# A change to a kernel

A Trainium2 kernel in raw Bass. Each change is traced through the code before it is run; then its result is given, and at the end why.

## The inputs

From the reference program:

~~~python
D_MODEL = 1024
BATCH = 1
SEQ = 1024
DEPTH = 1
DEC_BATCH = 8
DEC_SEQ = 1
PAST_LEN = 4096
PAGE_SIZE = 128
N_GROUPS = 4
W_GRP = D_MODEL // N_GROUPS
HEAD_DIM = 64
H_A = W_GRP // HEAD_DIM
H_C = W_GRP // HEAD_DIM
H_M = 4
HEAD_DIM_M = W_GRP // H_M
G_B = 4
GB_DIM = W_GRP // G_B
CHUNK = 128
QBLK = 128
C_PAIRS = ((128, 1), (512, 4), (2048, 16))
C_WIN = 2048
N_MEM = 256
N_BUCKETS = 32
MAX_DIST = 2048
CONV_W = 3
D_FF = ((8 * D_MODEL // 3 + 127) // 128) * 128
FORGET_BIAS_MEAN = 2.0
EPS = 1e-6
NEG = -1e30
PROJ_WIDTHS = (W_GRP, W_GRP, W_GRP, H_A, W_GRP, W_GRP, W_GRP, W_GRP, W_GRP, W_GRP)
D_IN = sum(PROJ_WIDTHS)
kernel_name = 'hybrid_fox_sgu_dilated_mem_decoder_step'
_drawn_inputs = setup_inputs
def setup_inputs(seed: int = 0) -> dict:
    key = jax.random.key(seed)
    ks = iter(jax.random.split(key, 40))
    def nrm(shape, scale=1.0):
        return scale * jax.random.normal(next(ks), shape, jnp.float32)
    n_pages = PAST_LEN // PAGE_SIZE
    n_used = DEC_BATCH * n_pages
    n_pool = n_used + (n_used + 3) // 4
    cw = min(C_WIN, PAST_LEN)
    page_table = jax.random.permutation(next(ks), n_pool)[:n_used].reshape(DEC_BATCH, n_pages).astype(jnp.int32)
    return {
        'x_prompt': nrm((BATCH, SEQ, D_MODEL)),
        'x_sample': nrm((DEC_BATCH, DEC_SEQ, D_MODEL)),
        'mem_prompt': nrm((BATCH, N_MEM, D_MODEL)),
        'cache_a_k': nrm((DEPTH, n_pool, PAGE_SIZE, H_A, HEAD_DIM)),
        'cache_a_v': nrm((DEPTH, n_pool, PAGE_SIZE, H_A, HEAD_DIM)),
        'cache_a_logf': jax.nn.log_sigmoid(FORGET_BIAS_MEAN + nrm((DEPTH, n_pool, PAGE_SIZE, H_A))),
        'cache_c_k': nrm((DEPTH, DEC_BATCH, cw, H_C, HEAD_DIM)),
        'cache_c_v': nrm((DEPTH, DEC_BATCH, cw, H_C, HEAD_DIM)),
        'cache_mem_k': nrm((DEPTH, DEC_BATCH, N_MEM, H_M, HEAD_DIM_M)),
        'cache_mem_v': nrm((DEPTH, DEC_BATCH, N_MEM, H_M, HEAD_DIM_M)),
        'state_ffn_conv': nrm((DEPTH, DEC_BATCH, CONV_W - 1, 2 * D_FF)),
        'page_table': page_table,
        'norm_mix': 1.0 + nrm((DEPTH, D_MODEL), 0.02),
        'w_in': nrm((DEPTH, D_MODEL, D_IN), D_MODEL ** -0.5),
        'b_forget': FORGET_BIAS_MEAN + nrm((DEPTH, H_A), 0.5),
        'qk_gain': 1.0 + nrm((DEPTH, 6, HEAD_DIM), 0.02),
        'w_spatial': nrm((DEPTH, G_B, CHUNK, CHUNK), CHUNK ** -0.5),
        'b_spatial': 1.0 + nrm((DEPTH, G_B, CHUNK), 0.1),
        'rel_bias': nrm((N_BUCKETS, H_C), 0.1),
        'norm_mem': 1.0 + nrm((DEPTH, D_MODEL), 0.02),
        'w_mem_kv': nrm((DEPTH, D_MODEL, 2 * W_GRP), D_MODEL ** -0.5),
        'norm_out': 1.0 + nrm((DEPTH, D_MODEL), 0.02),
        'w_out': nrm((DEPTH, D_MODEL, D_MODEL), D_MODEL ** -0.5),
        'norm_ffn': 1.0 + nrm((DEPTH, D_MODEL), 0.02),
        'w_up': nrm((DEPTH, D_MODEL, 2 * D_FF), D_MODEL ** -0.5),
        'conv_w': nrm((DEPTH, CONV_W, 2 * D_FF), CONV_W ** -0.5),
        'conv_b': nrm((DEPTH, 2 * D_FF), 0.02),
        'w_down': nrm((DEPTH, D_FF, D_MODEL), D_FF ** -0.5),
    }
def setup_inputs(seed=0):
    import zlib
    import numpy as np
    out = dict(_drawn_inputs(seed))
    spreads = {}
    factors = {'norm_mix': 2.825,
     'norm_mem': 2.837,
     'norm_out': 3.573,
     'norm_ffn': 2.936,
     'conv_b': 5.106}
    for name, (base, spread) in spreads.items():
        noise = np.random.default_rng([zlib.crc32(name.encode()), seed]).standard_normal(out[name].shape)
        drawn = base * np.exp(spread * noise) if base else spread * noise
        out[name] = jnp.asarray(drawn.astype(out[name].dtype))
    for name, factor in factors.items():
        out[name] = (out[name] * factor).astype(out[name].dtype)
    return out
~~~

## The kernel

This version passes the check below. Parts that the changes do not touch are left out, as marked.

~~~python
import math
import numpy as np
import concourse.bass as bass
from concourse import mybir
from concourse.alu_op_type import AluOpType as ALU
from contextlib import ExitStack
P = 128
DM, SEQ, NSAMP, NMEM = 1024, 1024, 8, 256
COLS = NSAMP + SEQ
KC = DM // P
NT = SEQ // P
WG, HD, NH = 256, 64, 4
# ... lines 13 to 21 left out
BLK = [(0, 512), (512, 260), (772, 512), (1284, 512), (1796, 512)]
# ... lines 23 to 29 left out
def branches_at(d):
    return sum(((d % dil) == 0) & (d <= win) for win, dil in BR)
def samp_dist():
    return [np.arange(128, 0, -1), 4 * np.arange(128, 32, -1), 16 * np.arange(128, 32, -1)]
def host_constants():
# ... lines 35 to 43 left out
    rs = np.ones((P, 4, NT)); rs[:, :, 0] = 0.0
# ... lines 45 to 71 left out
def build(nc, t):
# ... lines 73 to 77 left out
    with ctx:
# ... lines 79 to 112 left out
        qst, o = at("qst", [P, 2, NT, P], f32, hoff); kst, o = at("kst", [P, 2, NT, P], f32, o)
        qst0 = at("qst0", [P, NT, P], f32, u10_0)[0]
        kst0 = at("kst0", [P, NT, P], f32, 224416)[0]
        qhl, o = at("qhl", [P, 2, SEQ], f32r, o); khh, o = at("khh", [P, 2, SEQ], f32r, o)
        q1c, o = at("q1c", [HD + 2, 2, SEQ], f32r, o); klc, o = at("klc", [HD + 2, 2, SEQ], f32r, o)
        vring, o = at("vring", [P, 4, 4, WG], f32, o)
# ... lines 119 to 121 left out
        NW = 12
        whi, o = at("whi", [P, NW, 512], f32r, o); wlo, o = at("wlo", [P, NW, 512], f32r, o)
        wst, o = at("wst", [P, 4, 512], f32, o)
# ... lines 125 to 130 left out
        crow, o = at("crow", [4 * NT, 3, P], f32r, o)
        pidx, o = at("pidx", [P, 2], i32, o)
        pidx_end = o
        prep = R + 2 * NW * 2048 + 4 * 2048
# ... lines 135 to 139 left out
        sqt1 = at("sqt1", [P, 516], f32, R + 2 * NW * 2048 + 12 * 2048)[0]
        clm = at("clm", [4, NR], f32, R + 8 * 2048)[0]
        rtab = at("rtab", [4, NR], f32, R + (NW + 8) * 2048)[0]
        relb = at("relb", [32, NH], f32, R + (NW + 8) * 2048 + 4608)[0]
        o2 = R
        oN, o2 = at("oN", [P, NT, DM], f32, o2)
        att0 = o2
        mkd, o2 = at("mkd", [P, NSET, WG], f32, o2)
        vst, o2 = at("vst", [P, 2, NT, 2, HD + 1], f32, o2)
# ... lines 149 to 154 left out
        pts, o2 = at("pts", [P, 2, NT, P], f32, o2)
# ... lines 156 to 220 left out
        def S(name):
            if name not in sems:
                sems[name] = ctx.enter_context(nc.semaphore(name))
            return sems[name]
        units = [(b, tt) for b in range(5) for tt in ["S"] + list(range(NT))] + [(5, 0), (5, 1)]
# ... lines 226 to 232 left out
        WID = [w for _, w in BLK] + [512]
# ... lines 234 to 260 left out
        def chunk_turns():
            turns = {u: [] for u in range(-1, NU)}
            for b in range(1, 6):
                for kc in range(KC):
                    turns[UI[(b - 1, kc if kc < 4 else 7)]].append((b, kc))
            return turns
        CT = chunk_turns()
        CT_load = {u: [b * KC + kc + 4 for b, kc in CT[u] if b * KC + kc + 4 < 6 * KC] for u in range(NU)}
# ... lines 269 to 276 left out
        for u_ in range(NU):
            acc_ += k_room[u_]
            while n_ < NKP and acc_ * NKP >= (n_ + 1) * sum(k_room.values()) * 0.999:
                K_AT[u_].append(n_)
# ... lines 281 to 284 left out
        vpool = t["cache_a_v"].rearrange("o n p h e -> (o n) p (h e)")
        lfpool = t["cache_a_logf"].rearrange("o n p h -> (o n) (p h)")
        o_ka = t["o_ka"]; o_va = t["o_va"]; o_kc = t["o_kc"]; o_vc = t["o_vc"]; o_mk = t["o_mk"]; o_mv = t["o_mv"]
        def load_pages(sp, pool, seq, group, slot, pages=range(4), dst=ring, sem="ring_ld"):
            for j in pages:
                page = sp.value_load(ptab[0:1, bass.ds(seq * PAGES + (group * 4 + j), 1)], min_val=0, max_val=NPOOL - 1)
                sp.dma_start(dst[:, slot, j, :], pool[bass.ds(page, 1)].rearrange("o p c -> p (o c)"))\
                    .then_inc(S(f"{sem}{slot}"), 16)
# ... lines 293 to 301 left out
        cm = [(DIL, c, b0) for b0 in (0, 4) for c in range(3)] + [(MEMG, c, b0) for b0 in (0, 4) for c in range(2)]
        NCM = len(cm)
        def cm_load(sp, dst, i, sem, key):
            g, c, b0 = cm[i]
            if g == DIL:
                src = ck_rows(t["cache_c_" + key], c, b0)
                n = CROWS[c]
            else:
                src = t["cache_mem_" + key][0, b0:b0 + 4, c * P:(c + 1) * P].rearrange("b r h e -> r b (h e)")
                n = P
            sp.dma_start(dst[0:n], src).then_inc(sem, 16)
        HEADS = [(ATT, hh) for hh in range(NH)] + [(MEMG, hh) for hh in range(NH)] + [(DIL, hh) for hh in range(NH)]
        STEPS = len(HEADS) * NT
        DORD = [4, 5, 6, 7, 0, 1, 2, 3]
        XT = [7, 6, 5, 4, 3, 2, 1, 0, "S"]
        SX = {0: 0, 2: 1, 3: 2, 1: 3}
        OCOL = {ATT: 0, DIL: WG, MEMG: 3 * WG}
        PREP_AT = {4: "q0", 5: "k0", 6: "q1", 7: "k1"}
        def two(H):
            return HEADS[H][0] != MEMG
        def nblk(g):
            return NT - g % NT if two(g // NT) else 2
        def qtile(g):
            return NT - 1 - g % NT if two(g // NT) else g % NT
        big_to = [0]
        for g_ in range(STEPS):
            big_to.append(big_to[-1] + (nblk(g_) > 4))
        prep_list = [(H, p) for H in range(len(HEADS)) for p in ("q0", "k0", "q1", "k1") if p != "k1" or two(H)]
# ... lines 330 to 337 stand in the diff
            V_AT.setdefault(g_, []).append(k_)
        def vset(k):
            if k < NVA:
                return k // 8, k % 8 == 0, k % 8 == 7
            i = k - NVA
            ends = (3, 6, 8, 10)
# ... lines 344 to 357 stand in the diff
                SET_END[v_step[k_]] = SET_END.get(v_step[k_], []) + [(vset(k_)[0], k_)]
        CMK_AT = {38 + i: i for i in range(6)}
        CMK_AT.update({50 + i: 6 + i for i in range(4)})
        block = ctx.enter_context(nc.Block())
        @block.sync
        def _(sp):
            sp.dma_start(prm_a[:, :], t["prm"][:, 0:PR["gain"][1]]).then_inc(S("prm_ld"), 16)
            def w_load(q):
                b, kc = divmod(q, KC)
                src = t["w_in"][0, kc * P:(kc + 1) * P, BLK[b][0]:BLK[b][0] + WID[b]] if b < 5 else \
                    t["w_mem"][0, kc * P:(kc + 1) * P, :]
                if q >= 4:
                    sp.wait_ge(S("w_split"), q - 3)
                sp.dma_start(wst[:, q % 4, 0:WID[b]], src).then_inc(S(f"w_ld{q % 4}"), 16)
            def x_load(i):
                if i < 16:
                    src, w = t["xT"][:, i % 8, (i // 8) * 516:(i // 8) * 516 + 516], 516
                else:
                    src, w = t["memT"][:, i - 16, :], NMEM
                if 7 <= i < 16:
                    sp.wait_ge(S("x_split"), i - 6)
                    sp.wait_ge(S("x_sq"), i - 6)
                elif i >= 18:
                    sp.wait_ge(S("x_split"), i - 1)
                sp.dma_start(xslot(i)[:, 0:w], src).then_inc(xsem(i), 16)
            for kc in range(KC):
                x_load(kc)
                w_load(kc)
            for i in range(8, 16):
                x_load(i)
            sp.wait_ge(S("rtab"), 3)
            sp.dma_start(scr_r[4:8, :], rtab[:, :]).then_inc(S("rdram"), 16)
            sp.dma_start(scr_r[0:4, :], t["cmask"]).then_inc(S("rdram"), 16)
            for q in range(KC, KC + 4):
                w_load(q)
            def outputs(k):
                b, tt = k
                n = prompt_no[k]
                z = zo[:, n % 4, :]
                r = slice(tt * P, (tt + 1) * P)
                so = S(f"zo_out{n % 4}")
                if b == 2:
                    sp.wait_ge(S("ob_ready"), tt + 1)
                    sp.dma_start(scr_b[r, :], ob[:, tt % 2, :]).then_inc(S(f"ob_out{tt % 2}"), 16)
                    return
                if b in NORM:
                    sp.wait_ge(S("zo_dve"), NI[k] + 1)
                if b in COPY:
                    sp.wait_ge(S("act_z"), UI[k] + 1)
                dst = {0: (scr_q[0], o_ka), 1: (o_va,), 3: (scr_q[1], o_kc), 4: (o_vc, scr_q[2]), 5: (o_mk, o_mv)}[b]
                for i, d in enumerate(dst):
                    sp.dma_start(d[r, :], z[:, i * WG:(i + 1) * WG]).then_inc(so, 16)
            def pair(x, hp):
                return x[:, hp * P:(hp + 1) * P].rearrange("(t p) c -> p t c", p=P)
            def qk_load(hp):
                grp, par = HEADS[2 * hp][0], hp % 2
                nk = 2 if grp == MEMG else NT
                qd, kd = (qst0, kst0) if hp == 0 else (qst[:, par], kst[:, par])
                sp.dma_start(qd[:, :, :], pair(scr_q[grp], hp % 2)).then_inc(S(f"qk_ld{par}"), 16)
                sp.dma_start(kd[:, 0:nk, :], pair((o_ka, o_kc, o_mk)[grp], hp % 2)).then_inc(S(f"qk_ld{par}"), 16)
            for u, k in enumerate(units):
                b, tt = k
                for q in CT_load[u]:
                    w_load(q)
                if k == (0, 3):
                    sp.wait_ge(S("lft_pe"), 10)
                    for x in range(2):
                        sp.dma_start(mrow[x][:, :], t["mem"][x * P:(x + 1) * P]).then_inc(S(f"mrow_ld{x}"), 16)
                if k == (0, 5):
                    sp.wait_ge(S("const_ld"), 80)
                    sp.wait_ge(S("x_split"), 16)
                    sp.wait_ge(S("x_sq"), 16)
                    for s4 in range(4):
                        load_pages(sp, kpool, 0, s4, s4)
                if k == (1, 0):
                    sp.wait_ge(S("rdram"), 32)
                if b == 1 and tt != "S" and tt < 5:
                    row = tt + 3 if tt else 0
                    src = scr_r[row:row + 1, :]
                    sp.dma_start(scr_t[tt], bass.AP(src.tensor, src.offset, [[0, P], [1, NR]])).then_inc(S("toe_dram"), 16)
                if b == 4 and tt != "S" and tt >= 2 and tt < 6:
                    for i in (2 * (tt - 2), 2 * (tt - 2) + 1):
                        x_load(16 + i)
                for n in K_AT[u]:
                    if 4 <= n + 3 < NKP:
                        sp.wait_ge(S("k_used"), n)
                        load_pages(sp, kpool, (n + 3) // 8, (n + 3) % 8, (n + 3) % 4, (0, 1))
                if k == (2, 2):
                    for s4 in range(4):
                        uses = [m for m in prompt_no if prompt_no[m] % 4 == s4 and m[0] == 0]
                        sp.wait_ge(S(f"zo_out{s4}"), 16 * sum(n_out[m[0]] for m in uses))
                    sp.wait_ge(S("x_stat"), 2)
                    sp.wait_ge(S("lft_pe"), 10)
                    qk_load(0)
                if u >= 2 and units[u - 2][1] != "S":
                    outputs(units[u - 2])
                if k == (0, 4):
                    sp.wait_ge(S("zs_norm"), 1)
                    sp.dma_start(scr_qs[0], zs[:, 0:WG]).then_inc(S("qs_dram"), 16)
                    sp.wait_ge(S("qs_dram"), 16)
                    sp.dma_start(qb[:, :, :], bass.AP(scr_qs.tensor, scr_qs[0].offset, [[0, P], [1, 8 * WG]]))\
                        .then_inc(S("qb_ld"), 16)
                if k == (3, 0):
                    sp.wait_ge(S("crow"), 3)
                    for half, parts in ((0, (0, 1)), (1, (2, 2))):
                        for i, part in enumerate(parts):
                            sp.dma_start(scr_c[4 * half:4 * half + 4, i].rearrange("h (t p) -> h t p", p=P), crow[:, part, :].bitcast(f32))\
                                .then_inc(S("crow_dram"), 16)
                    sp.dma_start(t["o_lf"], lf[:, :]).then_inc(S("out"), 16)
            outputs(units[NU - 2])
            def v_load(hp):
                grp, par = HEADS[2 * hp][0], hp % 2
                nk = 2 if grp == MEMG else NT
# ... lines 471 to 479 left out
            def k_load(n):
                sp.wait_ge(S("k_used"), n - 3)
                if n < NKA:
                    load_pages(sp, kpool, n // 8, n % 8, n % 4)
                else:
                    cm_load(sp, ring[:, n % 4], n - NKA, S(f"ring_ld{n % 4}"), "k")
            sp.wait_ge(S("z_done"), NU)
            sp.wait_ge(S("crow_dram"), 64)
            c_rows(0)
            v_load(0)
            sp.wait_ge(S("toe_dram"), 80)
            sp.wait_ge(S("zo_out0"), 16 * sum(n_out[m[0]] for m in prompt_no if prompt_no[m] % 4 == 0 and m[0] != 2))
            toe_load(toeA[:, :], 0, "toeA_ld")
            for n in range(NKP, NKP + 3):
                k_load(n)
            c_rows(1)
            outputs(units[NU - 1])
            qk_load(1)
            v_load(1)
            sp.dma_start(oN[:, :, 2 * WG:3 * WG], scr_b.rearrange("(t p) c -> p t c", p=P)).then_inc(S("ob_ld"), 16)
            sp.wait_ge(S("zs_norm"), 3)
            sp.dma_start(scr_qs[1], zs[:, BLK[3][0]:BLK[3][0] + WG]).then_inc(S("qs_dram"), 16)
            sp.dma_start(scr_qs[2], zs[:, BLK[4][0] + WG:BLK[4][0] + 2 * WG]).then_inc(S("qs_dram"), 16)
            sp.dma_start(t["o_zs"], zs[:, :]).then_inc(S("out"), 16)
            for s4 in range(4):
                uses = [k for k in prompt_no if prompt_no[k] % 4 == s4]
                sp.wait_ge(S(f"zo_out{s4}"), 16 * sum(0 if k[0] == 2 else n_out[k[0]] for k in uses))
            for g in range(STEPS):
                H, s = divmod(g, NT)
                hp = H // 2
# ... lines 510 to 517 stand in the diff
                if H >= 3 and H % 2 == 1 and s == 0 and hp + 1 < 6:
                    sp.wait_ge(S("p_tp"), PN[(H, "k1" if two(H) else "q1")])
                    qk_load(hp + 1)
                if H >= 2 and H % 2 == 0 and s == 3 and hp + 1 < 6:
                    sp.wait_ge(S("s_pv"), 8 * H)
                    v_load(hp + 1)
                if g == 18:
                    sp.wait_ge(S("k_used"), NKA)
                    sp.wait_ge(S("qs_dram"), 48)
                    sp.dma_start(qb[:, :, :], bass.AP(scr_qs.tensor, scr_qs[1].offset, [[0, P], [1, 8 * WG]])).then_inc(S("qb_ld"), 16)
                if 38 <= g < 45:
                    k_load(NKA + 3 + g - 38)
                if g == 46:
                    sp.wait_ge(S("k_used"), NKA + 6)
                    sp.dma_start(qb[:, :, :], bass.AP(scr_qs.tensor, scr_qs[2].offset, [[0, P], [1, 8 * WG]])).then_inc(S("qb_ld"), 16)
                if g == 47:
                    for hh in range(2):
                        toe_load(toeC[:, hh, :], 1 + hh, f"toeC_ld{hh}")
                if g == 48:
                    for d in range(2):
                        sp.dma_start(wost[d][:, :, :], t["w_outL"][DORD[d]]).then_inc(S(f"wo_ld{d}"), 16)
                if H in (9, 10) and s == 1:
                    sp.wait_ge(S("s_nm"), 8 * H)
                    toe_load(toeC[:, (H - 9) % 2, :], H - 6, f"toeC_ld{(H - 9) % 2}")
            sp.wait_ge(S("acc_cp"), NSET)
            for q in range(4):
                sp.dma_start(scr_o[q], mkd[32 * q:32 * q + NH, :, :]).then_inc(S("acc_st"), 16)
            sp.wait_ge(S("k_used"), NKA + NCM)
# ... lines 546 to 549 left out
            sp.wait_ge(S("s_nm"), 4 * NT)
# ... lines 551 to 593 left out
        class LoopTargets:
            def __init__(self, eng, last):
                self.eng, self.reg, self.cur, self.base = eng, {}, {}, {}
                self.last = {name: (per, max(per, c)) for name, (per, c) in last.items()}
                for name, (per, c) in self.last.items():
                    self.reg[name] = eng.alloc_register(f"{name}_{len(targets)}")
                    targets.append(name)
                    eng.reg_mov(self.reg[name], c - per)
                    self.cur[name] = c - per
            def wait(self, name, c):
                c += self.base.get(name, 0)
                if c <= self.cur[name]:
                    return
                self.eng.reg_add(self.reg[name], self.reg[name], c - self.cur[name])
                self.cur[name] = c
                self.eng.wait_ge(S("const_ld"), 80)
                self.eng.wait_ge(S(name), self.reg[name])
# ... lines 611 to 616 left out
        class PassTargets:
            def __init__(self, eng):
                self.eng, self.cur = eng, {}
            def wait(self, name, c):
                if c > self.cur.get(name, 0):
                    self.cur[name] = c
                    self.eng.wait_ge(S(name), c)
        def zview(k):
            return ps[0:rows(k), bank[k], :]
        def wait_zo_free(e, k):
            n = prompt_no[k]
            if n >= 4:
# ... lines 629 to 631 left out
                done = sum(n_out[x[0]] for x in prompt_no if prompt_no[x] % 4 == n % 4 and prompt_no[x] < n and x[0] != 2)
# ... lines 633 to 647 left out
        def _(pe):
# ... lines 649 to 654 left out
            for c in range(3):
                n = CROWS[c]
                o_ = NR + sum(CROWS[:c])
                pe.matmul(ps[0:n, 7, 256 + NH * c:256 + NH * c + NH], coh[:, o_:o_ + n], relb[:, :], start=True, stop=True)\
                    .then_inc(S("rt_pe"), 1)
            def stats(half):
                pe.wait_ge(S("x_acc"), 8 * half + 8)
                cols = [(0, 0)] + [(1 + tt, NSAMP + tt * P) for tt in range(3)] if half == 0 else \
                    [(1 + tt, NSAMP + tt * P) for tt in range(3, NT)]
# ... lines 664 to 691 left out
            for u, k in enumerate(units):
# ... lines 693 to 701 left out
                for kc in range(KC):
                    if tt == "S" or (b == 5 and tt == 0):
                        pe.wait_ge(S("w_split"), b * KC + kc + 1)
# ... lines 705 to 708 left out
                    sl = (b * KC + kc) % NW
                    w = WID[b]
                    lh, ll = hhi[:, kc, c0:c0 + P], hlo[:, kc, c0:c0 + P]
                    out = ps[:, bank[k], 0:w]
                    pe.matmul(out, lh, whi[:, sl, 0:w], start=(kc == 0), stop=False)
                    pe.matmul(out, lh, wlo[:, sl, 0:w], start=False, stop=False)
                    i = pe.matmul(out, ll, whi[:, sl, 0:w], start=False, stop=(kc == KC - 1))
                    if tt == NT - 1 or (b == 5 and tt == 1):
# ... lines 717 to 719 left out
                if tt == NT - 1 or (b == 5 and tt == 1):
# ... lines 721 to 760 left out
            def slot_free(g):
                if g >= 2:
                    T_.wait("s_nm" if two((g - 2) // NT) else "s_exp", g - 1)
            def qk(g):
                H, s = divmod(g, NT)
# ... lines 766 to 794 left out
            def pv_(g):
                H, s = divmod(g, NT)
# ... lines 797 to 805 left out
            def v_sum(k):
                n, first, final = vset(k)
                T_.wait(f"vr_ld{k % 4}", v_total(k))
                T_.wait(f"vs_ld{k % 4}", v_total_sp(k))
                T_.wait("e_act", 1 if k < 32 else 2 if k < NVA else 3 if n < 10 else 4)
                if first:
                    T_.wait("acc_cp", n)
                for q in range(4):
                    if k < NVA:
                        e_, v = sA[:, k // 8, 4 * (k % 8) + q, :], vring[:, k % 4, q, :]
                    else:
                        grp, c, b0 = cm[k - NVA]
                        nk = CROWS[c] if grp == DIL else P
                        e_, v = (sC if grp == DIL else sM)[0:nk, c, b0 + q, :], vring[0:nk, k % 4, q, :]
                    m = pe.matmul(ps[32 * q:32 * q + NH, 7, 0:WG], e_, v, start=first, stop=final)
                m.then_inc(S("v_used"), 1)
# ... lines 822 to 829 left out
            for g in range(STEPS + 3):
                if 0 <= g - 2 < STEPS:
                    tp(g - 2)
                H, s = divmod(g, NT)
                piece = PREP_AT.get(s) if H + 1 < len(HEADS) else None
# ... lines 835 to 839 left out
                for k in V_AT.get(g, ()):
# ... lines 841 to 960 left out
        def _(act):
            def split_hi(q):
                b = q // KC
                act.wait_ge(S(f"w_ld{q % 4}"), 16 * (q // 4 + 1))
                if q >= NW:
                    act.wait_ge(S("w_used"), q - NW + 1)
# ... lines 967 to 969 left out
                act.activation(whi[:, q % NW, 0:WID[b]], wst[:, q % 4, 0:WID[b]], ACT.Copy).then_inc(S("w_hi"), 1)
# ... lines 971 to 1024 left out
            for u, k in enumerate(units):
                b, tt = k
                for bb, kc in CT[u]:
                    split_hi(bb * KC + kc)
# ... lines 1029 to 1059 left out
                for n in K_AT[u]:
                    if 4 <= n + 3 < NKP:
                        act.wait_ge(S("k_used"), n)
                        load_pages(act, kpool, (n + 3) // 8, (n + 3) % 8, (n + 3) % 4, (2, 3))
                if k == (1, NT - 1):
# ... lines 1065 to 1088 left out
            def ex(g):
                W = P * nblk(g)
                T_.wait("s_nm", g + 1)
                if not two(g // NT):
                    T_.wait("s_tpa", g - 1)
                src = lg[:, g % 2, 0:W] if two(g // NT) else SBANK(g % 2)[:, 0:W]
# ... lines 1095 to 1101 left out
            def set_copy(n, k):
                T_.wait("v_used", k + 1)
                act.activation(mkd[:, n, :], ps[:, 7, 0:WG], ACT.Copy).then_inc(S("acc_cp"), 1)
            def samp_exp(half):
                T_.wait("sub", half + 1)
                v = sA[:, 4 * half:4 * half + 4].rearrange("p b g h -> p (b g h)")
                act.activation(v, v, ACT.Exp).then_inc(S("e_act"), 1)
            def samp_exp_cm():
                for g, s_ in ((1, sC), (2, sM)):
                    T_.wait("sub", 2 + g)
                    v = s_[:, :, :, :].rearrange("p c b h -> p (c b h)")
                    act.activation(v, v, ACT.Exp).then_inc(S("e_act"), 1)
                T_.wait("en_sub", 2)
                for g in range(2):
                    act.activation(small[0:8, g, 136:140], small[0:8, g, 136:140], ACT.Exp).then_inc(S("en_act"), 1)
            sq_no = [0]
            def o_square(x, tt):
                T_.wait("o_sq", sq_no[0])
                act.activation(osqj[:, :], oN[:, tt, x * WG:(x + 1) * WG], ACT.Square,
                               accum_out=sso[:, 8 * SX[x] + tt:8 * SX[x] + tt + 1]).then_inc(S("o_sq"), 1)
                sq_no[0] += 1
            for s in PREP_AT:
                hi(0, PREP_AT[s])
            for g in range(STEPS + 4):
                for n, k in SET_END.get(g - 1, ()):
                    set_copy(n, k)
                if 0 <= g - 2 < STEPS:
                    eva(g - 2)
                H, s = divmod(g, NT)
                piece = PREP_AT.get(s) if H + 1 < len(HEADS) else None
                if piece and (piece != "k1" or two(H + 1)):
# ... lines 1133 to 1138 stand in the diff
                    samp_exp(1)
                if g == 62:
                    samp_exp_cm()
                if 40 <= g < 56:
                    T_.wait("ob_ld", 16)
                    T_.wait("dve_set", 7)
                    T_.wait("s_o", 4 * NT)
                    o_square((0, 2)[(g - 40) // 8], (g - 40) % 8)
                if 72 <= g < 80:
                    T_.wait("s_o", 8 * NT)
                    o_square(3, g - 72)
                if g >= 92:
                    T_.wait("s_o", g - 3)
                    o_square(1, qtile(g - 4))
            def w_out_hi(d):
                act.wait_ge(S("wo_gain"), d + 1)
                if d >= 2:
                    act.wait_ge(S("out_pe"), d - 1)
                act.activation(wohi[:, d % 2], wost[d % 2][:, :, :], ACT.Copy).then_inc(S("wo_hi"), 1)
            def turn_hi(x):
                r = NSAMP if XT[x] == "S" else P
                act.wait_ge(S("ot_pe"), x + 1)
                act.activation(ocols(hhi, x), OBANK(x, r), ACT.Copy).then_inc(S("o_hi"), 1)
            act.wait_ge(S("acc_st"), 64)
            act.wait_ge(S("s_pv"), STEPS)
            w_out_hi(0)
            act.wait_ge(S("oS"), 4)
            for g in range(4):
# ... lines 1167 to 1257 left out
        def _(dve):
# ... lines 1259 to 1288 left out
            def split_lo(q):
                dve.wait_ge(S("w_hi"), q + 1)
                dve.tensor_tensor(wlo[:, q % NW, 0:WID[q // KC]], wst[:, q % 4, 0:WID[q // KC]],
                                  whi[:, q % NW, 0:WID[q // KC]].bitcast(f32), ALU.subtract).then_inc(S("w_split"), 1)
            def x_lo(i):
# ... lines 1294 to 1298 left out
                dve.scalar_tensor_tensor(out=hlo[:, kc, c], in0=xslot(i)[:, 0:w], scalar=gain[:, s, kc:kc + 1],
                                         in1=hhi[:, kc, c].bitcast(f32), op0=ALU.mult, op1=ALU.subtract)\
                    .then_inc(S("x_split"), 1)
            for kc in range(KC):
                x_lo(kc)
                split_lo(kc)
# ... lines 1305 to 1315 left out
            dve.tensor_tensor(lmask[:, :].rearrange("p (s g) -> p s g", g=PAGES),
                              sc[:, :, PAGES - 1:PAGES].broadcast_to([P, 2 * NH * P // PAGES, PAGES]), sc, ALU.subtract)\
# ... lines 1318 to 1358 left out
            def forget(k):
# ... lines 1360 to 1364 left out
                else:
                    out = fa[:, 0:32].rearrange("p (h t) -> p t h", t=NT)[:, k[1]]
# ... lines 1367 to 1383 left out
            def new_key(g):
# ... lines 1385 to 1390 left out
                if g == 0:
                    link(dve.tensor_tensor(sn, sn, lf[0:8, 32:36], ALU.subtract))
# ... lines 1393 to 1406 left out
            def subtract_a(half):
                T_.wait("gmax", half + 1)
                mb = small[:, 0, 64:96].rearrange("p (b h) -> p b h", b=8)
                for b in range(4 * half, 4 * half + 4):
                    i = dve.tensor_tensor(sA[:, b], sA[:, b], mb[:, b:b + 1, :].broadcast_to([P, PAGES, NH]), ALU.subtract)
                i.then_inc(S("sub"), 1)
            def subtract_cm(g):
                T_.wait("gmax", 2 + g)
                m = small[:, g, 64:96]
                s_ = sC if g == 1 else sM
                nc_ = 3 if g == 1 else 2
                v = s_[:, :, :, :].rearrange("p c b h -> p c (b h)")
                dve.tensor_tensor(v, v, m.unsqueeze(1).broadcast_to([P, nc_, 32]), ALU.subtract).then_inc(S("sub"), 1)
            def new_weight(g):
                t3 = small[0:8, g, 96:128]
                link(dve.tensor_tensor(t3, small[0:8, g, 64:96], cv("e8", 8), ALU.mult))
                link(dve.tensor_reduce(out=small[0:8, g, 132:136], in_=t3.rearrange("p (b h) -> p h b", b=8), axis=AX.X,
                                       op=ALU.add))
                dve.tensor_tensor(small[0:8, g, 136:140], small[0:8, g, 128:132], small[0:8, g, 132:136], ALU.subtract)\
                    .then_inc(S("en_sub"), 1)
            def key_sums(g):
                T_.wait("e_act", 2 if g == 0 else g + 2)
                dve.tensor_reduce(out=small[:, g, 32:64].rearrange("p (b h) -> p b h", b=8), in_=gview(g), axis=AX.X,
                                  op=ALU.add).then_inc(S("esum"), 1)
            def forget_bias(half):
                T_.wait("k_used", 32 * (half + 1))
                T_.wait("lft_cp", 4)
                v = sA[:, 4 * half:4 * half + 4].rearrange("p b g h -> p (b g h)")
                link(dve.tensor_tensor(v, v, biasA[:, 4 * half:4 * half + 4].rearrange("p b g h -> p (b g h)"), ALU.add))
            def early_softmax():
                forget_bias(0)
                new_key(0)
                maxima(0, 0, 4)
            T_ = PassTargets(dve)
            pending = None
            for u, k in enumerate(units):
                b, tt = k
                if b == 4 and tt != "S" and tt >= 2 and tt < 6:
                    for i in (2 * (tt - 2), 2 * (tt - 2) + 1):
                        x_lo(16 + i)
                grans = list(K_AT[u])
                def granule(n):
                    def kw():
                        dve.wait_ge(S("qb_ld"), 16)
                        dve.wait_ge(S(f"ring_ld{n % 4}"), k_total(n))
                    k_dot(n, n // 8, n % 8, n % 4, qb[:, n // 8:n // 8 + 1, :], kw, lambda: dve.wait_ge(S("k_mul"), n + 1))
                if grans:
# ... lines 1454 to 1459 stand in the diff
                for n in grans:
                    granule(n)
                if k == (0, 3):
                    stat_copy(1)
                    dve.wait_ge(S("rs_row"), 2)
                if b == 5:
                    dve.wait_ge(S("rs_row"), 3)
                if b in NORM:
                    reduce_sq(k)
                if b == 1:
                    forget(k)
                if b in NORM:
                    pending = k
                if k == (1, NT - 1):
                    dve.wait_ge(S("dve_z"), DI[k] + 1)
                    dve.scalar_tensor_tensor(out=fb[:, :], in0=fa[:, :], scalar=-1.0, in1=fa[:, :], op0=ALU.mult,
                                             op1=ALU.min).then_inc(S("forget"), 1)
                if k == (2, "S"):
                    dve.wait_ge(S("fb_act"), 2)
                    dve.scalar_tensor_tensor(out=lf[:, :], in0=fa[:, :], scalar=0.0, in1=fb[:, :], op0=ALU.min,
                                             op1=ALU.subtract).then_inc(S("forget"), 1)
                    dve.wait_ge(S("forget"), 2)
                    dve.tensor_tensor_scan(npre[:, :], cv("rs"), lf[:, 0:32], 0.0, ALU.mult, ALU.subtract)\
                        .then_inc(S("forget"), 1)
                if k == (2, 1):
                    dve.wait_ge(S("csum_pe"), 1)
                    dve.tensor_copy(fb[:, 0:32], ps[:, 7, 0:32]).then_inc(S("forget"), 1)
                if k == (2, 3):
                    dve.wait_ge(S("crow"), 2)
                    dve.tensor_tensor(crow[:, 1, :], ps[0:32, 7, 64:64 + P], crow[:, 0, :].bitcast(f32), ALU.subtract)\
# ... lines 1490 to 1512 left out
            def lo(H, piece):
# ... lines 1514 to 1516 left out
                if piece[0] == "q":
                    m = dve.tensor_tensor(qhl[HD:P, H % 2, c], ps[r0:r0 + HD, 4 if H == 0 else 1, 0:w], qhl[0:HD, H % 2, c].bitcast(f32),
                                          ALU.subtract)
                else:
                    m = dve.tensor_tensor(klc[0:HD, H % 2, c], ps[r0:r0 + HD, 5 if H == 0 else 3, 0:w], khh[0:HD, H % 2, c].bitcast(f32),
                                          ALU.subtract)
                m.then_inc(S("p_lo"), 1)
            lgs = [0]
            def score(g):
                H, s = divmod(g, NT)
# ... lines 1527 to 1556 left out
            def out(g):
                grp, hh = HEADS[g // NT]
# ... lines 1559 to 1585 left out
            def w_out_lo(d):
                dve.wait_ge(S("wo_hi"), d + 1)
                dve.tensor_tensor(wolo[:, d % 2], wost[d % 2][:, :, :], wohi[:, d % 2].bitcast(f32), ALU.subtract)\
# ... lines 1589 to 1631 left out
            def turn_lo(x):
                r = NSAMP if XT[x] == "S" else P
                dve.wait_ge(S("o_hi"), x + 1)
                dve.tensor_tensor(ocols(hlo, x), OBANK(x, r), ocols(hhi, x).bitcast(f32), ALU.subtract).then_inc(S("o_lo"), 1)
            for s in PREP_AT:
                lo(0, PREP_AT[s])
            for g in range(STEPS + 3):
                H, s = divmod(g, NT)
# ... lines 1640 to 1643 left out
                piece = PREP_AT.get(s) if H + 1 < len(HEADS) else None
# ... lines 1645 to 1711 left out
            def up_lo(i, src):
                half, q4 = i // 2, i % 2
                v = (slice(None), half, slice(4 * q4, 4 * q4 + 4))
                dve.tensor_tensor(ulo[v].rearrange("p k c -> p (k c)"), src,
                                  uhi[v].rearrange("p k c -> p (k c)").bitcast(f32), ALU.subtract).then_inc(S("f_split"), 1)
# ... lines 1717 to 1733 left out
            for n, kc in enumerate(DORD):
                dve.wait_ge(S("h2_hi"), n + 1)
                dve.scalar_tensor_tensor(out=hlo[:, kc, :], in0=x2[:, kc, :], scalar=gain[:, 3, kc:kc + 1],
                                         in1=hhi[:, kc, :].bitcast(f32), op0=ALU.mult, op1=ALU.subtract)\
# ... lines 1738 to 1778 left out
            def gated(w, j, gp, between=None):
# ... lines 1780 to 1785 left out
                dve.tensor_tensor(alo[:, gp, j, :], convA[:, :], ahi[:, gp, j, :].bitcast(f32), ALU.subtract)\
# ... lines 1787 to 1791 left out
            def group(w, G, gp, downs, ups):
                G0 = isinstance(G, int) and G == 0
                for k in range(4):
                    if downs and k < 2:
                        w("f_hi", 8 + k + 1, 6)
                        dve.tensor_tensor(dlo[:, k, :], fst[:, k], dhi[:, k, :].bitcast(f32), ALU.subtract)\
# ... lines 1798 to 1825 left out
            for k in range(2):
                dve.wait_ge(S("f_hi"), 8 + 6 * (NGRP - 2) + 2 + k + 1)
                dve.tensor_tensor(dlo[:, k, :], fst[:, k], dhi[:, k, :].bitcast(f32), ALU.subtract).then_inc(S("f_split"), 1)
            for d in range(KC):
                dve.wait_ge(S("f_pe"), 4 + 12 * (NGRP - 1) + d + 1)
                dve.tensor_tensor(c3(x2[:, d, :]), U3(d % 2), c3(x2[:, d, :]), ALU.add).then_inc(S("f_free"), 1)
        @block.gpsimd
        def _(pool):
            pool.memset(nhalf[:, :], -0.5).then_inc(S("pool_chain"), 1)
            pool.wait_ge(S("const_ld"), 80)
            for i in range(2):
                pool.indirect_dma_start(out=lfp[:, i, :], out_offset=None, in_=lfpool,
                                        in_offset=bass.IndirectOffsetOnAxis(ap=pidx[:, i:i + 1], axis=0))\
                    .then_inc(S("lfp_ld"), 16)
            pool.affine_select(out=wsT[:, :, :], in_=wsT[:, :, :], compare_op=ALU.is_ge, fill=0.0, base=0,
                               pattern=[[0, NH], [1, P]], channel_multiplier=-1).then_inc(S("ws_mask"), 2)
            chain = [1]
            def inverse_rms(out, src, width, done, value):
                r = src.shape[0]
                n = src.shape[1]
                pool.tensor_scalar(out, src, 1.0 / width, EPS, ALU.mult, ALU.add).then_inc(S("pool_chain"), 1)
                chain[0] += 1
                pool.wait_ge(S("pool_chain"), chain[0])
                pool.tensor_tensor(out, out, nhalf[0:r, 0:n], ALU.pow).then_inc(S(done), 1)
            def max_all(n, g, a, b):
                pool.wait_ge(S("pm"), n)
                pool.partition_all_reduce(small[:, g, 64 + a:64 + b], small[:, g, a:b], P, RMAX).then_inc(S("gmax"), 1)
            def x_add(i):
                c = slice((i // 8) * 516, (i // 8) * 516 + 516)
                pool.wait_ge(S("x_sq"), i + 1)
                if i % 8 == 0:
                    pool.sem_inc(S("x_acc"), 1)
                    return
# ... lines 1859 to 1868 stand in the diff
            inverse_rms(rsx[:, 0:4], ssx[:, 0:4], DM, "rs_row", 1)
# ... lines 1870 to 1877 stand in the diff
                if k == (1, 0):
                    pool.wait_ge(S("x_stat"), 2)
                    inverse_rms(rsx[:, 9:11], ssx[:, 9:11], DM, "rs_row", 3)
                if k in NI:
                    i, r, nh = NI[k], rows(k), NORM[k[0]][1]
                    pool.wait_ge(S("ss_dve"), i + 1)
                    if i >= 2:
                        pool.wait_ge(S("zo_dve"), i - 1)
                    inverse_rms(rsn[0:r, i % 2, 0:nh], ssn[0:r, i % 2, 0:nh], HD, "rs_norm", i + 1)
                if k == (4, 5):
                    max_all(1, 0, 0, 16)
            def v_load(k):
# ... lines 1890 to 1896 stand in the diff
            pool.wait_ge(S("rs_norm"), len(norm_units))
            pool.memset(q1c[HD:HD + 2, :, :].bitcast(f32), 1.0).then_inc(S("q_ones"), 1)
# ... lines 1899 to 1907 stand in the diff
                    inverse_rms(rso[:, 0:24], sso[:, 0:24], WG, "rs_o", 1)
                v_load(k)
            pool.wait_ge(S("o_sq"), 28)
            inverse_rms(rso[:, 28:32], sso[:, 28:32], WG, "rs_o", 2)
            pool.wait_ge(S("o_sq"), 32)
            inverse_rms(rso[:, 24:28], sso[:, 24:28], WG, "rs_o", 3)
            pool.wait_ge(S("o_sq"), 36)
            inverse_rms(rso[0:8, 32:36], sso[0:8, 32:36], WG, "rs_o", 4)
def kernel(x_prompt, x_sample, mem_prompt, cache_a_k, cache_a_v, cache_a_logf, cache_c_k, cache_c_v,
           cache_mem_k, cache_mem_v, state_ffn_conv, page_table, norm_mix, w_in, b_forget, qk_gain,
           w_spatial, b_spatial, rel_bias, norm_mem, w_mem_kv, norm_out, w_out, norm_ffn, w_up,
           conv_w, conv_b, w_down):
    import concourse.bacc as bacc
    from concourse.bass_utils import run_bass_kernel_spmd as run
    a = lambda x: np.asarray(x)
    xp, xs, mem = a(x_prompt)[0], a(x_sample)[:, 0], a(mem_prompt)[0]
    fmaj = lambda x: x.T.reshape(KC, P, -1).transpose(1, 0, 2)
    vec = lambda v: a(v).reshape(-1, P).T
    order = [0, 1, 4, 5, 2, 3, 6, 7]
    state = a(state_ffn_conv)[0].reshape(NSAMP, 2, 2 * FT, P).transpose(3, 2, 1, 0)
    wide = lambda v: np.broadcast_to(a(v).reshape(1, -1), (P, a(v).size))
    cw, cb = a(conv_w)[0], a(conv_b)[0]
    prm = np.concatenate([
        vec(cw[0]), vec(cw[1]), vec(cw[2]), vec(cb),
        vec(norm_mix), vec(norm_mem), vec(norm_out)[:, order], vec(norm_ffn),
        wide(a(qk_gain)[0]), a(b_spatial)[0].T, wide(b_forget),
        wide(a(w_spatial)[0, :, 0, 0]), wide(a(b_spatial)[0, :, 0]), wide(a(rel_bias)[0])], 1)
    wu = a(w_up)[0].reshape(2, 4, P, 2, NGRP, 256)
# ... lines 1936 to 1962 left out
    return (y[NSAMP:].reshape(1, SEQ, DM), y[:NSAMP].reshape(NSAMP, 1, DM),
            heads(r["o_ka"], (1, SEQ)), heads(r["o_va"], (1, SEQ)),
            lf[:, 0:32].reshape(P, NH, NT).transpose(2, 0, 1).reshape(1, 1, SEQ, NH),
# ... lines 1966 to 1971 left out
~~~

## The check

Each version is built for the chip and then run in the instruction-level simulator with its race detector on. The run must end, and the outputs must be finite and agree with the reference within bounds. A version can fail by a data race, a semaphore race, a deadlock, NaN or inf, wrong values, a read of memory that it has not written, or a refusal by the build. The simulator fills memory that was never written with NaN and refuses most reads of bytes that still belong to an earlier tile.

## Change 1, to the kernel above

~~~diff
--- before.py
+++ after.py
@@ -330,8 +330,8 @@
         PN = {k: i + 1 for i, k in enumerate(prep_list)}
         NVA = NSAMP * PAGES // 4
         NV = NVA + NCM
-        V0, V1, V2 = 8, 28, 44
-        v_step = [4 + k * 12 // V0 for k in range(V0)] + [16 + (k - V0) * 16 // (V1 - V0) for k in range(V0, V1)] + \
+        V0, V1, V2 = 12, 26, 34
+        v_step = [4 + k for k in range(V0)] + [16 + (k - V0) * 16 // (V1 - V0) for k in range(V0, V1)] + \
             [32 + (k - V1) * 32 // (V2 - V1) for k in range(V1, V2)] + [64 + (k - V2) * 23 // (NV - V2) for k in range(V2, NV)]
         V_AT = {}
         for k_, g_ in enumerate(v_step):
@@ -344,14 +344,14 @@
             n = next(x for x in range(4) if i < ends[x])
             return 8 + n, i in (0, 3, 6, 8), i + 1 == ends[n]
         def v_total(k):
-            return sum(64 if n < V0 else 32 if n < NVA else 16 for n in range(k % 4, k + 1, 4))
+            return sum(32 if n < NVA else 16 for n in range(k % 4, k + 1, 4))
         def v_total_sp(k):
-            return sum(32 for n in range(k % 4, min(k + 1, NVA), 4) if n >= V0)
+            return sum(32 for n in range(k % 4, min(k + 1, NVA), 4))
         def k_total(n):
             return 64 * (n // 4 + 1) if n < NKA else 64 * (NKA // 4) + 16 * ((n - NKA) // 4 + 1)
         V_PAIR = {}
-        for k_ in range(V0, NVA):
-            V_PAIR.setdefault(v_step[k_ - 4], []).append(k_)
+        for k_ in range(NVA):
+            V_PAIR.setdefault(max(v_step[k_ - 4], 3) if k_ >= 4 else 0, []).append(k_)
         SET_END = {}
         for k_ in range(NV):
             if vset(k_)[2]:
@@ -510,8 +510,9 @@
                 if g < 16:
                     k_load(NKP + 3 + g)
                 for k in V_PAIR.get(g, ()):
-                    sp.wait_ge(S("v_used"), k - 3)
-                    load_pages(sp, vpool, k // 8, k % 8, k % 4, (2, 3), vring, "vs_ld")
+                    if k >= V0:
+                        sp.wait_ge(S("v_used"), k - 3)
+                        load_pages(sp, vpool, k // 8, k % 8, k % 4, (2, 3), vring, "vs_ld")
                 if H in (1, 2) and s == 0:
                     sp.wait_ge(S("s_qk"), 8 * H)
                     c_rows(H + 1)
@@ -1133,6 +1134,11 @@
                     hi(H + 1, piece)
                 if g < STEPS:
                     ex(g)
+                for n in V_PAIR.get(g, ()):
+                    if n < V0:
+                        if n >= 4:
+                            T_.wait("v_used", n - 3)
+                        load_pages(act, vpool, n // 8, n % 8, n % 4, (2, 3), vring, "vs_ld")
                 if g == 2:
                     samp_exp(0)
                 if g == 20:
@@ -1454,6 +1460,8 @@
                     granule(grans.pop(0))
                 if u == 1:
                     dve.wait_ge(S("rs_row"), 1)
+                for bb, kc in CT[u]:
+                    split_lo(bb * KC + kc)
                 if pending:
                     finish_norm(pending)
                     pending = None
@@ -1859,10 +1867,6 @@
                 if i % 8 > 1:
                     pool.wait_ge(S("x_acc"), i)
                 pool.tensor_tensor(sacx[:, c], sacx[:, c], (sqt0 if i % 2 else sqt1)[:, :], ALU.add).then_inc(S("x_acc"), 1)
-            def split_lo(q):
-                pool.wait_ge(S("w_hi"), q + 1)
-                pool.tensor_tensor(wlo[:, q % NW, 0:WID[q // KC]], wst[:, q % 4, 0:WID[q // KC]],
-                                   whi[:, q % NW, 0:WID[q // KC]].bitcast(f32), ALU.subtract).then_inc(S("w_split"), 1)
             for i in range(8):
                 x_add(i)
             pool.wait_ge(S("st_cp"), 1)
@@ -1870,8 +1874,6 @@
             for i in range(8, 16):
                 x_add(i)
             for u, k in enumerate(units):
-                for bb, kc in CT[u]:
-                    split_lo(bb * KC + kc)
                 if k == (0, 3):
                     pool.wait_ge(S("st_cp"), 2)
                     inverse_rms(rsx[:, 4:9], ssx[:, 4:9], DM, "rs_row", 2)
@@ -1890,7 +1892,7 @@
                 if k >= 4:
                     pool.wait_ge(S("v_used"), k - 3)
                 if k < NVA:
-                    load_pages(pool, vpool, k // 8, k % 8, k % 4, range(4) if k < V0 else (0, 1), vring, "vr_ld")
+                    load_pages(pool, vpool, k // 8, k % 8, k % 4, (0, 1), vring, "vr_ld")
                 else:
                     cm_load(pool, vring[:, k % 4], k - NVA, S(f"vr_ld{k % 4}"), "v")
             pool.wait_ge(S("z_done"), NU)
@@ -1899,9 +1901,9 @@
             for k in range(NV):
                 if k == 17:
                     max_all(2, 0, 16, 32)
-                if k == 38:
+                if k == 33:
                     max_all(3, 1, 0, 32)
-                if k == 43:
+                if k == 36:
                     max_all(4, 2, 0, 32)
                 if k == 66:
                     pool.wait_ge(S("o_sq"), 24)
~~~

### Trace

**Step 1. The hunks.**
- Schedule: `V0, V1, V2` become 12, 26, 34. This moves `v_step`, `V_AT` and `SET_END`.
- `v_total` counts 32 per page group below `NVA`; `v_total_sp` counts 32 for every such group; `V_PAIR` covers all of `range(NVA)`, with keys 0 or `max(v_step[k-4], 3)`.
- SP issues pages (2,3) only for `k >= V0`.
- ACT issues pages (2,3) for `n < V0` into `vring`, semaphores `vs_ld0..3`, waiting on `v_used`.
- DVE gets `split_lo` per unit; Pool loses its definition and its calls (`w_hi`, `w_split`, `wlo`, `wst`).
- Pool issues only pages (0,1). `max_all(3)` moves to k=33 and `max_all(4)` to k=36.

**Step 2. Numbers of the schedule.** NVA = 8·32/4 = 64, NCM = 10, NV = 74.
- k 0..11 run at steps 4..15.
- k 12..25 run at 16 + (k-12)·16//14: 16, 17, 18, 19, 20, 21, 22, 24, up to 30.
- k 26..33 run at 32, 36, ..., 60.
- k 34..73 run at 64 + (k-34)·23//40: 64, 64, 65, 65, 66, 66, 67, up to 86.

**Step 3. Do the load totals match?** For k=0, Pool gives two DMAs = 32 on `vr_ld0` and ACT gives 32 on `vs_ld0`. `v_total(0)` = 32 and `v_total_sp(0)` = 32. For k=12 the slot has uses 0, 4, 8, 12: 128 and 128; three of the `vs` shares come from ACT and one from SP. For k=64 the totals are 16·32+16 and 16·32. All agree.

**Step 4. Can two issuers blur one `vs_ld` semaphore?** SP issues k=12 after `sp.wait_ge(S("v_used"), k - 3)`, value 9. That is v_sum(8) complete, and v_sum(8) had waited for `vs_ld0` at 96. No ACT increment is then outstanding. For k=4, ACT waits `v_used` 1, so v_sum(0) has consumed load 0. Only one use per slot is ever in flight, and the wait asks for its full 32. This also closes the overwrite of `vring` slots.

**Step 5. Is `vring` free at ACT's step 0?** Pool waits `z_done` before its loads; ACT has no such printed wait there. From `hoff`, qst, kst, qhl, khh, q1c and klc take 6·8192 = 49152 bytes, so `vring` occupies 49152..65536. The addresses of hhi and hlo are left out, but two `[P, 8, 1032]` arrays fill 66048 bytes, so the earlier tenant is probably hlo, read by PE matmuls. ACT's loads follow `ex(0)`, which waits `s_nm` 1, which DVE posts from the scores of PE's qk(0). That matmul follows every projection on PE, and the Trainium skill states that MATMULs complete in program order. DVE's own hlo writes were earlier still. The access is ordered.

**Step 6. Can ACT's new waits close a cycle?** At g=4, ACT waits for v_sum(0), placed at PE step 4. That needs `vs_ld0` (ACT g=0), Pool's pages, and `e_act` 1 from `samp_exp(0)` at ACT g=2. All lie before the wait. At g=11, n=11 waits `v_used` 8, v_sum(7) at PE step 11, whose load n=7 was issued at ACT g=7. `ex(g)` and `hi` are issued before the wait, so DVE and PE can reach that point. `T_` values rise 1..8, then `set_copy(0)` asks 8 at g=12. No cycle appears.

**Step 7. Set boundaries.** A first group waits `acc_cp` n, given by ACT at the step after the set's end.
- k=7 at 11, k=8 at 12: fine. k=15/16 at 19/20, 23/24 at 28/29, 31/32 at 52/56, 39/40 at 66/67, 47/48 at 71/72, 63/64 at 80/81: fine.
- k=55 and 56 both fall at 76; 66 and 67 at 82; 69 and 70 at 84; 71 and 72 at 85.

Does PE at 76 block on ACT at 77? ACT needs only `ex(76)`, `hi` and `eva(74)`. Whether qk(76) and the prep precede the `V_AT` loop is in the left-out lines 835 to 839. The old numbers give evidence: k=23 and 24 both came to 28 (16+240//20 and 16+256//20), with s=4 and a prep piece, and 69/70 both came to 83 in a dilated head. That program finished, so qk(g) and the piece are not behind the loop. Steps 76, 84 and 85 have s=4, 4, 5 and the same kinds of work. `o_square(3, ...)` at 76 waits `s_o` 64, which is long past. This closes by inference from the old schedule.

**Step 8. SP's pace.** k=38 is issued at SP step 64 and used at 66; k=44 at 67 and used at 69; k=52 at 72 and used at 74. The margin is at least two steps. At g=67 and g=72 the `V_PAIR` loop stands before the waits on `s_pv` and `p_tp`, and these name work finished by PE about one step earlier. At g=12..15 `k_load` waits on DVE granules of earlier steps. No stall is permanent.

**Step 9. The maxima.** k=33 follows v_load(32), which needs v_sum(28) at step 40 (formerly 42). k=36 follows v_load(35), needing v_sum(31) at 52 (formerly v_sum(38), also 52). `gmax` 3 and 4 are thus available no later. In the other direction, Pool's pages 33 and 36 are used at 60 and 65, while the cache keys are scheduled at 38..43 and 50..53. For k=17, the use moves from 23 to 21. `pm` 2 needs key group 63, apparently at DVE step 15, and `samp_exp(1)` at ACT g=20 already needs the result. The exact line posting `pm` is left out; step 21 looks late enough.

**Step 10. `split_lo` on DVE.** The function already exists there with the same waits, and its operands were already used for q 0..7. At unit (0,7) DVE waits `w_hi` 13..16. ACT gives these after `w_used` 1..4, from PE inside (0,7). At (1,7), q=23 needs `w_used` 12, PE at (1,7) kc=3. Could PE or ACT need DVE's later `finish_norm(pending)` of unit u-1? PE would only if consecutive units shared a bank; ACT would only if its unit u-1 awaited that norm. Bank numbers and ACT's lines 1029 to 1059 are left out; nothing printed shows such a wait. `finish_norm` of u-2 was done in unit u-1.

SP's `w_load(q)` at u waits `w_split` q-3, given by DVE at u. The granule before the split needs ring loads issued with n-3, a group of an earlier unit, so SP is not needed at u. Later granules follow the split.

**Step 11. Memory of the split.** `wlo` slot reuse is covered by ACT's `act.wait_ge(S("w_used"), q - NW + 1)` before `w_hi`. `wst` reuse is covered by `w_split`. `rtab` under `wlo` slot 8 was overwritten by Pool after `w_hi` alone, and DVE waits for the same value. Pool's later waits (`x_stat`, `st_cp`, `ss_dve`) stand on their own.

**Step 12. Weighing.** No fault is met in the printed lines. The riskiest new access is ACT's load into `vring` at g=0, closed by `T_.wait("s_nm", g + 1)`. The residual risks are a deadlock in the unit loop around the moved split, or at the crowded set boundaries. The forecast is a pass.

Verdict before the run: it passes the check (chance of passing: 82 in 100).

### Result

The version deadlocked.

~~~text
DeadlockException: Deadlock detected!
simulate(): machine quiescent with 42 timeline(s) still parked — deadlock:
  core 0 I-11650: parked on SemWait { wait: SyncWait { sync_type: semaphore, id: 101, ant_name: Some("x_ld0"), wait_mode: sem_ge_imm, wait_value: Some(64), wait_reg: None }, receive_overhead_ns: 4 }
  core 0 I-14052: parked on SemWait { wait: SyncWait { sync_type: semaphore, id: 220, ant_name: Some("x_hi"), wait_mode: sem_ge_imm, wait_value: Some(17), wait_reg: None }, receive_overhead_ns: 7 }
  core 0 I-16703: parked on SemWait { wait: SyncWait { sync_type: semaphore, id: 223, ant_name: Some("ss_dve"), wait_mode: sem_ge_imm, wait_value: Some(22), wait_reg: None }, receive_overhead_ns: 8 }
  core 0 I-1684: parked on SemWait { wait: SyncWait { sync_type: semaphore, id: 110, ant_name: Some("w_split"), wait_mode: sem_ge_imm, wait_value: Some(43), wait_reg: None }, receive_overhead_ns: 0 }
  core 0 I-5894: parked on SemWait { wait: SyncWait { sync_type: semaphore, id: 188, ant_name: Some("dve_z"), wait_mode: sem_ge_imm, wait_value: Some(30), wait_reg: None }, receive_overhead_ns: 29 }
[cut]
~~~

## Trying a fix

The message is cut, and it names no engines; the printed code identifies three lines. `w_split` 43 is SP's `sp.wait_ge(S("w_split"), q - 3)` for q = 46, in `CT_load` at unit (4,2). SP issues `x_load(16)` only after that `w_load(46)`. Likely ACT therefore waits for `x_ld0` 64, and DVE's `x_lo(16)` for `x_hi` 17. The 43rd `w_split` comes from `split_lo(42)`, which change 1 moved from Pool to DVE, behind `x_lo(16 + i)` in the same unit. SP, DVE and ACT so wait in a ring. Unit (4,3) would repeat it with q = 47 and `x_load(18)`. The repair can let the split run before DVE asks for the memory chunks. Putting it first in DVE's unit loop matches ACT's order, `split_hi` first, and cures both units without touching SP.

~~~diff
--- before.py
+++ after.py
@@ -1448,4 +1448,6 @@
             for u, k in enumerate(units):
                 b, tt = k
+                for bb, kc in CT[u]:
+                    split_lo(bb * KC + kc)
                 if b == 4 and tt != "S" and tt >= 2 and tt < 6:
                     for i in (2 * (tt - 2), 2 * (tt - 2) + 1):
@@ -1461,6 +1463,4 @@
                 if u == 1:
                     dve.wait_ge(S("rs_row"), 1)
-                for bb, kc in CT[u]:
-                    split_lo(bb * KC + kc)
                 if pending:
                     finish_norm(pending)
~~~

`split_lo(42)` now needs only `w_hi` 43, which ACT gives at the top of its unit, so SP reaches `x_load(16)` and the ring opens; (4,3) follows alike. The split also moves ahead of the first granule and `rs_row` 1, which neither `split_hi` nor the weight loads need. Counts and addresses stay. The main risk is a fault that the first hid in the attention steps, where ACT's `vs_ld` loads and the new `v_step` have not run yet. A pass is more likely. Chance of passing: 77 in 100.

The patched version passed the check.

The run confirms that the split ahead of `x_lo` opens the ring, and the attention steps pass as well; the patched version was not run on a chip. This cures the fault, and the split stays on DVE. What it gives up: in a unit with both a split and a granule, the first granule now stands behind waits for `w_hi`, four of them at (b, 7). Issuing `x_load` before `w_load` on SP is another place to mend. That ACT runs `x_hi` was a guess at left-out lines. The try's "the printed code identifies three lines" counts too many: of the five waits shown, it holds the lines of two, SP's for `w_split` 43 and Pool's for `ss_dve` 22. The lines that wait for `x_ld0` 64 and `x_hi` 17 are left out; that they belong to ACT and to `x_lo(16)` is inferred, and it fits the values in the message and the pass after the split was moved.

## Why change 1 failed

The rule comes from the code: each engine's block stops at its first unmet wait, so whatever stands behind that wait is withheld too. Before the change Pool ran `split_lo` at the top of its unit loop, where no memT chunk was read, so SP could pass `w_load` and then issue `x_load`. The Trainium skill's page on debugging hangs lists an unsatisfiable set of semaphore waits as a cause of hangs, so a chip would hang too (not run).

The trace in hindsight. Step 10 went wrong. It said "SP's `w_load(q)` at u waits `w_split` q-3, given by DVE at u" and then concluded "so SP is not needed at u", having examined only the ring granule in front of the split. The branch with `x_lo(16 + i)`, printed above that granule in DVE's loop, was not examined. Units (0,7) and (1,7) were traced with numbers, but not (4,2), the first unit where `split_lo` and `x_lo` meet.

Step 10 also looked for the danger in bank numbers and in an ACT wait on `finish_norm`; the ring needs neither. The patched version leaves `finish_norm` where it was and passes.

Step 12 kept a deadlock around the moved split only as a residual risk and still gave 82. Its sentence "No fault is met in the printed lines" overlooks that both deciding orders, `w_load` before `x_load` on SP and `x_lo` before `split_lo` on DVE, are printed. The schedule numbers of step 2 and the load totals of step 3 hold.

To carry over. When a producer step moves to another engine's queue, list every wait and every read of freshly loaded data that now stands before it there, and check at each unit, the special ones included, whether that data is issued behind a wait for the moved step's own semaphore.
